# A change to a kernel

A Trainium2 kernel in Tile. Each change is traced through the code before it is run; then its result is given, and at the end why.

## The inputs

From the reference program:

~~~python
D_MODEL = 1024
BATCH = 1
SEQ = 256
DEPTH = 2
PLE_DIM = 256
N_EVEN = (DEPTH + 1) // 2
N_ODD = DEPTH // 2
D_CONV_A = D_MODEL // 2
CONV_A_WIDTH = 3
GDN_HEADS = 4
GDN_DK = D_MODEL // 8
GDN_DV = D_MODEL // 8
GDN_CONV_WIDTH = 4
GDN_CHUNK = 64
DIFF_HEADS = 4
DIFF_DH = D_MODEL // 16
DIFF_QBLK = 128
NUM_BUCKETS = 32
MAX_DISTANCE = 128
D_CONF = D_MODEL // 2
CONF_WIDTH = 31
D_FF = 11 * D_MODEL // 4
N_EXPERTS = 8
TOP_K = 2
D_FF_EXPERT = 7 * D_MODEL // 2
MOE_BLOCK = 256
EPS = 1e-6
EV_WIDTHS = (D_CONV_A, D_CONV_A, D_CONV_A,
             GDN_HEADS * GDN_DK, GDN_HEADS * GDN_DK, GDN_HEADS * GDN_DV,
             GDN_HEADS * GDN_DV, GDN_HEADS, GDN_HEADS)
EV_IN = 3 * D_CONV_A + 2 * GDN_HEADS * GDN_DK + 2 * GDN_HEADS * GDN_DV + 2 * GDN_HEADS
EV_OUT = D_CONV_A + GDN_HEADS * GDN_DV
OD_WIDTHS = (DIFF_HEADS * 2 * DIFF_DH, DIFF_HEADS * 2 * DIFF_DH, DIFF_HEADS * 2 * DIFF_DH, 2 * D_CONF)
OD_IN = 3 * DIFF_HEADS * 2 * DIFF_DH + 2 * D_CONF
~~~

The reference program's inputs, by name, type and shape:

~~~text
x: float32 [1, 256, 1024]
p: float32 [2, 1, 256, 256]
norm_mix_g: float32 [2, 1024]
norm_ffn_g: float32 [2, 1024]
norm_ple_g: float32 [2, 1024]
final_norm_g: float32 [1024]
ev_w_in: float32 [1, 1024, 3592]
ev_conv_a: float32 [1, 3, 512]
ev_gdn_conv: float32 [1, 4, 1536]
ev_gdn_A_log: float32 [1, 4]
ev_gdn_dt_bias: float32 [1, 4]
ev_gdn_norm_g: float32 [1, 128]
ev_w_out: float32 [1, 1024, 1024]
od_w_in: float32 [1, 1024, 2560]
od_lambda: float32 [1, 4, 64]
od_diff_norm_g: float32 [1, 128]
od_conf_dw_w: float32 [1, 31, 512]
od_conf_dw_b: float32 [1, 512]
od_conf_ln_g: float32 [1, 512]
od_conf_ln_b: float32 [1, 512]
od_w_out: float32 [1, 1024, 1024]
rel_bias: float32 [32, 4]
ffn_w_gate_up: float32 [1, 1024, 5632]
ffn_w_down: float32 [1, 2816, 1024]
moe_router: float32 [1, 1024, 8]
moe_w_gate_up: float32 [1, 8, 1024, 7168]
moe_w_down: float32 [1, 8, 3584, 1024]
ple_w_proj: float32 [2, 256, 1024]
ple_w_gate: float32 [2, 1024, 1024]
~~~

## The kernel

This version passes the check below. Parts that the changes do not touch are left out, as marked.

~~~python
import math
from contextlib import ExitStack
import concourse.bass as bass
import concourse.tile as tile
from concourse import mybir
from concourse._compat import with_exitstack
F32 = mybir.dt.float32
F32R = mybir.dt.float32r
I32 = mybir.dt.int32
AF = mybir.ActivationFunctionType
ALU = mybir.AluOpType
AX = mybir.AxisListType
MUL, ADD, SUB, MAX = ALU.mult, ALU.add, ALU.subtract, ALU.max
P = 128
D = 1024
T = 256
NB = 2
KT = D // P
EPS = 1e-6
DFF = 2816
DFE = 3584
NE = 8
LEVELS = (2, 4, 8, 16, 32, 64)
BL = 384
NEG = -1.0e30
LAMBDA_INIT = 0.8 - 0.6 * math.exp(-0.3)
C_ID, C_UPI, C_STR, C_STU, C_LM, C_NM1, C_IO, C_IO8 = 0, 128, 256, 384, 512, 896, 960, 1088
C_N = 1096
# ... lines 29 to 42 left out
    oh = np.zeros((33, BL), np.float32)
# ... lines 44 to 52 left out
_COLUMNS = [("norm_mix_g", "mix"), ("norm_ffn_g", "ffn"), ("norm_ple_g", "ple"), ("ev_conv_a", "conva"), ("ev_gdn_conv", "gconv"),
            ("od_conf_dw_w", "dw"), ("od_conf_dw_b", "cb"), ("od_conf_ln_g", "lng"), ("od_conf_ln_b", "lnb")]
_ROWS = ["ev_gdn_dt_bias", "ev_gdn_A_log", "ev_gdn_norm_g", "od_diff_norm_g", "od_lambda", "final_norm_g"]
_SMALL = [n for n, _ in _COLUMNS] + _ROWS
AT = {"mix": 0, "ffn": 16, "ple": 32, "conva": 48, "gconv": 60, "dw": 108, "cb": 232, "lng": 236, "lnb": 240}
N_COL = 244
N_ROW = (4 + 4 + 128, 128 + 256, 1024)
def pack_small(given):
    import numpy as np
    cols = np.concatenate([np.asarray(given[n]).reshape(-1, P) for n, _ in _COLUMNS], 0)
    row = np.concatenate([np.asarray(given[n]).reshape(1, -1) for n in _ROWS], 1)
    return np.ascontiguousarray(cols.T), row
# ... lines 65 to 69 left out
    ple_w_proj, ple_w_gate, prm_in, row_in, cst_in, oh_in, out, stage=99,
):
    nc = tc.nc
    pe, act, dve, pool, sync = nc.tensor, nc.scalar, nc.vector, nc.gpsimd, nc.sync
    cp = ctx.enter_context(tc.tile_pool(name="cp", bufs=1))
    wr = ctx.enter_context(tc.tile_pool(name="wr", bufs=1))
    gp = ctx.enter_context(tc.tile_pool(name="gp", bufs=1))
    ar = ctx.enter_context(tc.tile_pool(name="ar", bufs=1))
    dr = ctx.enter_context(tc.tile_pool(name="dr", bufs=1, space=bass.MemoryType.DRAM))
    ps = ctx.enter_context(tc.tile_pool(name="ps", bufs=1, space=bass.MemoryType.PSUM))
    def pa(name, shape=(P, 512)):
        return ps.tile(list(shape), F32, tag="a", name=name, bufs=4)
    def s2(name, shape, dt=F32):
        return ar.tile(list(shape), dt, tag="s2", name=name, bufs=S2_BUFS)
    def py(name, shape=(P, 512)):
        return ps.tile(list(shape), F32, tag="y", name=name, bufs=2)
    def pt(name, shape=(P, 512)):
        return ps.tile(list(shape), F32, tag="t", name=name, bufs=2)
    h = cp.tile([P, NB, D], F32, name="h")
    xv = x.rearrange("o (b p) d -> p (o b) d", p=P)
    cst = cp.tile([P, C_N], F32, name="cst")
    prm = cp.tile([P, N_COL], F32, name="prm")
    row = cp.tile([P, N_ROW[0]], F32, name="row")
# ... lines 93 to 98 left out
    ident = cst[:, C_ID : C_ID + P]
# ... lines 100 to 102 left out
    iota = cst[:, C_IO : C_IO + P]
    iota8 = cst[:, C_IO8 : C_IO8 + NE]
    ones = cp.tile([P, P], F32, name="ones")
    pool.memset(ones, 1.0)
    def pcol(name, i):
        at = AT[name] + i
        return prm[:, at : at + 1]
    def wsplit(raw, name):
        n, per = raw.shape[1], math.prod(raw.shape[2:])
        step = max(1, min(n, SPL_COLS // per))
        res = []
        for i in range(0, n, step):
            shape = [P, min(step, n - i)] + list(raw.shape[2:])
            wh = wr.tile(shape, F32R, tag="wh", name=f"h_{name}_{i}", bufs=SPL_BUFS)
            wl = wr.tile(shape, F32R, tag="wl", name=f"l_{name}_{i}", bufs=SPL_BUFS)
            act.copy(wh, raw[:, i : i + step])
            last["wsplit"] = dve.tensor_tensor(wl, raw[:, i : i + step], wh.bitcast(F32), SUB)
            res += [(wh[:, j], wl[:, j]) for j in range(shape[1])]
        return res
    early, last = {}, {}
    def after(*names):
        stack = ExitStack()
        for n in names:
            stack.enter_context(tc.issue_after(last[n].ins))
        return stack
    def wraw(view, shape, name, tag=None):
        raw = early.pop(name, None)
        if raw is None:
            if tag:
                raw = gp.tile([P] + list(shape), F32, tag=tag, name=f"r_{name}", bufs=XT_BUFS)
            else:
                raw = wr.tile([P] + list(shape), F32, tag="raw", name=f"r_{name}", bufs=RAW_BUFS)
            sync.dma_start(raw, view)
        return raw
    def wload(view, shape, name, tag=None):
        return wsplit(wraw(view, shape, name, tag), name)
    def mm(o, a, b, start, stop, shared=False):
        last["mm"] = pe.matmul(o, a, b, start=start, stop=stop, skip_group_check=shared)
    def mm3(o, a, b, start, stop, shared=False):
        mm(o, a[0], b[0], start, False, shared)
        mm(o, a[0], b[1], False, False, shared)
        mm(o, a[1], b[0], False, stop, shared)
    def parts(shape, tag, name, pool_, bufs=1):
        return (pool_.tile(shape, F32R, tag=tag + "h", name=name + "h", bufs=bufs),
                pool_.tile(shape, F32R, tag=tag + "l", name=name + "l", bufs=bufs))
    def split(dst, src, scale=None):
        if scale is None:
            last["high"] = act.copy(dst[0], src)
            last["split"] = dve.tensor_tensor(dst[1], src, dst[0].bitcast(F32), SUB)
        else:
            last["high"] = act.activation(dst[0], src, AF.Copy, scale=scale)
            last["split"] = dve.scalar_tensor_tensor(dst[1], src, scale, dst[0].bitcast(F32), MUL, SUB)
    def sub2(pr, *idx):
        return pr[0][idx], pr[1][idx]
    uid = [0]
    def rsqrt(v, n):
        uid[0] += 1
        y = gp.tile([P, n], F32, tag=f"rq{n}", name=f"rq{uid[0]}", bufs=2)
        t = gp.tile([P, n], F32, tag=f"rt{n}", name=f"rt{uid[0]}", bufs=2)
        dve.tensor_scalar(t.bitcast(I32), v.bitcast(I32), 1, None, ALU.logical_shift_right)
        dve.tensor_scalar(y.bitcast(I32), t.bitcast(I32), -1, 0x5F3759DF, MUL, ADD)
        for _ in range(3):
            dve.scalar_tensor_tensor(t, y, -0.5, y, MUL, MUL)
            dve.tensor_tensor(t, t, v, MUL)
            last["rsqrt"] = dve.scalar_tensor_tensor(y, t, 1.5, y, ADD, MUL)
        return y
    HALF = (slice(0, 512), slice(512, 1024))
    def sum_sq(ss, name, b, i):
        junk = s2(f"jk_{name}{b}{i}", [P, 512])
        act.activation(junk, h[:, b, HALF[i]], AF.Square, accum_out=ss[:, i : i + 1])
    def inv_root(ss, name, n):
        m = gp.tile([P, n], F32, tag=f"ms{n}", name=f"ms_{name}", bufs=2)
        ss = ss.rearrange("q (b i) -> q b i", i=2)
        dve.tensor_tensor(m, ss[:, :, 0], ss[:, :, 1], ADD)
        dve.tensor_scalar(m, m, 1.0 / D, EPS, MUL, ADD)
        return rsqrt(m, n)
    def inv_rms(name, b):
        ss = gp.tile([P, 2], F32, tag="ss", name=f"ss_{name}{b}", bufs=2)
        for i in range(2):
            sum_sq(ss, name, b, i)
        return inv_root(ss, f"{name}{b}", 1)
    def transpose_h(gname, k):
        q = (pt, py)[k // 4](f"nt_{gname}_{k}", (P, 2, T))
        for b in range(NB):
            for j in range(2):
                pe.transpose(q[:, j, b * P : (b + 1) * P], h[:, b, (k + j) * P : (k + j + 1) * P], ident)
        return q
    def late_norm_T(gname):
        xT = parts([P, KT, T], "xT", f"x_{gname}", gp, bufs=XT_BUFS)
        for k in range(0, KT, 2):
            q = transpose_h(gname, k)
            for j in range(2):
                split(sub2(xT, slice(None), k + j), q[:, j, :], scale=pcol(gname[:3], 8 * int(gname[3]) + k + j))
        return xT, [inv_rms(gname, b) for b in range(NB)]
    def spread(r, name):
        q = pt(f"sp_{name}", (P, T))
        for b in range(NB):
            mm(q[:, b * P : (b + 1) * P], r[b].to_broadcast([P, P]), ident, True, True)
        rB = gp.tile([P, T], F32, tag="rB", name=f"rB_{name}")
        act.copy(rB, q)
        return rB, rB[:, None, :].to_broadcast([P, 2, T])
    def tview(w, r0, nr, c0, ncol):
        return w[r0 : r0 + nr, c0 : c0 + ncol].rearrange("(k q) c -> q k c", q=P)
    def proj_T(w, c0, xT, name):
        wt = [wload(tview(w, k * P, 4 * P, c0, 512), (4, 512), f"{name}{k}") for k in (0, 4)]
        banks = [pa(f"{name}a", (P, 2, T)), pa(f"{name}b", (P, 2, T))]
        for k in range(KT):
            for c in range(4):
                mm3(banks[c // 2][:, c % 2, :], sub2(wt[k // 4][k % 4], slice(None), slice(c * P, c * P + P)), sub2(xT, slice(None), k),
                    k == 0 and c % 2 == 0, k == KT - 1, True)
        return banks
    def proj_tok(w, c0, xT, name, kts=KT, alloc=None):
        banks = [(alloc or pa)(f"{name}_{b}") for b in range(NB)]
        for k0 in range(0, kts, 4):
            n = min(4, kts - k0)
            wt = wload(tview(w, k0 * P, n * P, c0, 512), (n, 512), f"{name}{k0}")
            for k in range(k0, k0 + n):
                for b in range(NB):
                    mm3(banks[b], sub2(xT, slice(None), k, slice(b * P, b * P + P)), wt[k - k0], k == 0, k == kts - 1)
        return banks
    def proj4(w, src, name, order, halves=()):
        banks = [[pa(f"{name}_{b}{i}") for i in range(2)] for b in range(NB)]
        for n, k0 in enumerate(order):
            wt = wload(tview(w, k0 * P, 2 * P, 0, D), (2, D), f"{name}{k0}")
            for b in range(NB):
                for k in (0, 1):
                    for i, s in enumerate(HALF):
                        mm3(banks[b][i], src(k0 + k, slice(b * P, b * P + P)), sub2(wt[k], slice(None), s),
                            n == 0 and k == 0, not halves and n == len(order) - 1 and k == 1)
        for i in range(2 if halves else 0):
            wt = wload(tview(w, halves[0] * P, 4 * P, i * 512, 512), (4, 512), f"{name}h{i}")
            for b in range(NB):
                for k in range(4):
                    mm3(banks[b][i], src(halves[0] + k, slice(b * P, b * P + P)), wt[k], False, k == 3)
        return banks
    def of(xT):
        return lambda k, s: sub2(xT, slice(None), k, s)
    def add_proj(w, src, name, order, scale=None):
        for b, qs in enumerate(proj4(w, src, name, order)):
            for q, s in zip(qs, HALF):
                if scale is None:
                    last["h"] = dve.tensor_tensor(h[:, b, s], q, h[:, b, s], ADD)
                else:
                    dve.scalar_tensor_tensor(h[:, b, s], q, scale[b], h[:, b, s], MUL, ADD)
    def ple_T(i, bank):
        pr = wraw(p[i, 0].rearrange("(b q) c -> q b c", q=P), (NB, 256), f"pr{i}")
        pT = (s2(f"pTh{i}", [P, 2, T], F32R), s2(f"pTl{i}", [P, 2, T], F32R))
        q = bank(f"pp{i}", (P, 2, T))
        for k in range(2):
            for b in range(NB):
                pe.transpose(q[:, k, b * P : (b + 1) * P], pr[:, b, k * P : (k + 1) * P], ident)
        split(pT, q)
        return pT
    def ple_proj(i, pT):
        raw = wraw(tview(ple_w_proj[i], 0, 2 * P, 0, D), (2, D), f"pj{i}")
        if i == 0:
            wt = wsplit(raw, f"pj{i}")
            wt = {(k, n): sub2(wt[k], slice(None), HALF[n]) for k in range(2) for n in range(2)}
        else:
            wt = {}
            for k in range(2):
                for n in range(2):
                    wt[k, n] = (s2(f"pwh{i}{k}{n}", [P, 512], F32R), s2(f"pwl{i}{k}{n}", [P, 512], F32R))
                    with after("yh", "yl"):
                        split(wt[k, n], raw[:, k, HALF[n]])
        banks = [[pa(f"pj{i}_{b}{n}") for n in range(2)] for b in range(NB)]
        def product(b, k, n):
            mm3(banks[b][n], sub2(pT, slice(None), k, slice(b * P, b * P + P)), wt[k, n], k == 0, k == 1)
        def copies(b):
            o = [s2(f"pj{i}{b}{n}", [P, 512]) for n in range(2)]
            for q, t in zip(banks[b], o):
                act.copy(t, q)
            return o
        return [lambda b=b, k=k, n=n: product(b, k, n) for b in range(NB) for n in range(2) for k in range(2)], copies
    def ple(i, o, tail=None):
        xT, r = late_norm_T(f"ple{i}")
        banks = proj4(ple_w_gate[i], of(xT), f"pg{i}", (0, 2), (4,))
        def gated(b, n):
            g = s2(f"pg{i}{b}{n}", [P, 512])
            act.activation(g, banks[b][n], AF.Sigmoid, scale=r[b])
            dve.tensor_tensor(g, g, o[b][n], MUL)
            dve.tensor_tensor(h[:, b, HALF[n]], g, h[:, b, HALF[n]], ADD)
        if tail is None:
            for b in range(NB):
                for n in range(2):
                    gated(b, n)
            return
        for n in range(2):
            for b in range(NB):
                gated(b, n)
                tail[0](b, n)
            for b in range(NB):
                tail[1](b, n)
    def layer0_mixer():
        with tc.tile_pool(name="l0", bufs=1) as lp:
            W = ev_w_in[0]
            sm, gB = row[:, 0:8], row[:, 8:136]
            def small(name, shape=(P, NB, 4)):
                return lp.tile(list(shape), F32, name=name)
            def pz(n, name):
                return (py, pt)[n](name, (P, 4, P))
            def col4(t):
                return t[:, :, None].to_broadcast([P, 4, P])
            xT, r = late_norm_T("mix0")
            rB, rB2 = spread(r, "mix0")
            yT = parts([P, KT, T], "xT", "y0", gp, bufs=XT_BUFS)
            gb = [[pa(f"in_og{b}{i}", (P, 260)) for i in range(2)] for b in range(NB)]
            for k0 in range(0, KT, 2):
                wt = wload(tview(W, k0 * P, 2 * P, 3072, 520), (2, 520), f"in_og{k0}")
                for k in (k0, k0 + 1):
                    for b in range(NB):
                        for i in range(2):
                            mm3(gb[b][i], sub2(xT, slice(None), k, slice(b * P, b * P + P)), sub2(wt[k - k0], slice(None), slice(i * 260, i * 260 + 260)),
                                k == 0, k == KT - 1)
            sg = [lp.tile([P, 512], F32, name=f"sg{b}") for b in range(NB)]
            af, bf = small("af"), small("bf")
# ... lines 319 to 375 left out
            def rows(src, n, name):
                q = pz(n, name)
                for hd in range(4):
                    pe.transpose(q[:, hd, :], src(hd, n), ident)
                return q
            def sums(q, dst, name):
                jk = s2(name, [P, 4, P])
                for hd in range(4):
                    act.activation(jk[:, hd, :], q[:, hd, :], AF.Square, accum_out=dst[:, hd : hd + 1])
# ... lines 385 to 387 left out
            for n in range(NB):
                q = rows(kT, n, f"pkt{n}")
                sums(q, nk[:, n], f"jkk{n}")
                krow.append(lp.tile([P, 4, P], F32, name=f"krow{n}"))
# ... lines 392 to 398 left out
            for n in range(NB):
                Ti.append(lp.tile([P, 4, P], F32, name=f"Ti{n}"))
# ... lines 401 to 403 left out
            for n in range(NB):
# ... lines 405 to 410 left out
                tt = lp.tile([P, 4, 64], F32, tag="Ym", name=f"tt{n}", bufs=2)
# ... lines 412 to 417 left out
                act.copy(U[n], pu)
            def pairs(t, b, half):
                return t.rearrange("q u (m two b) -> q (u m) two b", two=2, b=b)[:, :, half, :]
            for lv, b in enumerate(LEVELS):
                last = lv == len(LEVELS) - 1
                for n in range(NB):
# ... lines 424 to 426 left out
                    Ym = lp.tile([P, 4, 64], F32, tag="Ym", name=f"Ym{b}{n}", bufs=2)
# ... lines 428 to 518 left out
            rs = lp.tile([P, T], F32, name="rs")
# ... lines 520 to 534 left out
    def layer0_ffn():
        with tc.tile_pool(name="ffn", bufs=1) as lp:
            W = ffn_w_gate_up[0]
# ... lines 538 to 548 left out
            for c in range(nt // 2):
                wt = []
                for k in (0, 4):
                    raw = wr.tile([P, 4, 2, 256], F32, tag="raw", name=f"r_gu{c}{k}", bufs=RAW_BUFS)
# ... lines 553 to 568 left out
    def spare(e, c, k):
        return ("xTh", "xTl")[(7 * e + c) % 2] if k == 2 and (e, c) < SPARE else None
    def layer1_mixer():
        with tc.tile_pool(name="l1", bufs=1) as lp:
            W = od_w_in[0]
# ... lines 574 to 576 left out
            tb = lp.tile([33, 4], F32, name="tb")
            dve.memset(tb[32:33, :], NEG)
            act.dma_start(tb[0:32, :], rel_bias)
            oh = lp.tile([33, BL], F32, name="oh")
            act.dma_start(oh, oh_in)
            bd = dr.tile([4, P * BL + BL], F32, name="bd")
# ... lines 583 to 593 left out
            row1 = lp.tile([P, N_ROW[1]], F32, name="row1")
            pool.dma_start(row1, row_in[0:1, N_ROW[0] : N_ROW[0] + N_ROW[1]].to_broadcast([P, N_ROW[1]]))
            lv = row1[:, 128:384].rearrange("q (a two c) -> q a two c", a=2, two=2)
            lpr = lp.tile([P, 2, 64], F32, name="lpr")
            dve.tensor_tensor(lpr, lv[:, :, 0, :], lv[:, :, 1, :], MUL)
            le = lp.tile([P, 2], F32, name="le")
            dve.tensor_reduce(le, lpr, AX.X, ADD)
            act.activation(le, le, AF.Exp)
            nlam = lp.tile([P, 1], F32, name="nlam")
            dve.tensor_tensor(nlam, le[:, 1:2], le[:, 0:1], SUB)
            dve.tensor_scalar(nlam, nlam, -LAMBDA_INIT, None, ADD)
            gB = lp.tile([P, P], F32, name="gB1")
            act.mul(gB, row1[:, 0:128], 1.0 - LAMBDA_INIT)
            cg = [lp.tile([P, 2, T], F32, name=f"cg{j}") for j in range(2)]
            cc = [lp.tile([P, 2, T], F32, name=f"cc{j}") for j in range(2)]
# ... lines 609 to 614 left out
            def conformer_conv():
                banks = {}
                for c, first in enumerate(CONV_DVE):
                    for sft in range(first, 31):
                        if sft == first:
                            banks[c] = pa(f"cv{c}", (P, T))
                        if (sft - first) % 4 == 0:
                            dg = lp.tile([P, 4, P], F32, tag="dg", name=f"dg{c}{sft}", bufs=2)
# ... lines 623 to 640 left out
            sso = lp.tile([P, NB, 4], F32, name="sso1")
            for n in range(NB):
                nk = P * (n + 1)
                for hp in (0, 2):
# ... lines 645 to 653 left out
                    nmx = lp.tile([P, 2, 2], F32, tag="nmx", name=f"nmx{n}{hp}", bufs=2)
                    z = lp.tile([P, 2, 2], F32, tag="z", name=f"z{n}{hp}", bufs=2)
# ... lines 656 to 681 left out
            so = lp.tile([P, 8], F32, name="so1")
# ... lines 683 to 705 left out
            var = lp.tile([P, NB], F32, name="var")
# ... lines 707 to 724 left out
    def layer1_moe(pT):
        lp = ctx.enter_context(tc.tile_pool(name="moe", bufs=1))
        wrt = lp.tile([P, KT, NE], F32, name="wrt")
        act.dma_start(wrt, moe_router[0].rearrange("(k q) c -> q k c", q=P))
        products, copies = ple_proj(1, pT)
        xT = gp.tile([P, KT, T], F32, tag="xTh", name="x_ffn1", bufs=XT_BUFS)
        ss = gp.tile([P, NB * 2], F32, name="ss_ffn1")
# ... lines 732 to 738 left out
                    dve.tensor_scalar(xT[:, k + j, :], q[:, j, :], pcol("ffn", 8 + k + j), None, MUL)
                else:
                    last["x"] = act.activation(xT[:, k + j, :], q[:, j, :], AF.Copy, scale=pcol("ffn", 8 + k + j))
        rr = inv_root(ss, "ffn1", NB)
        last["r"] = last["rsqrt"]
        r = [rr[:, b : b + 1] for b in range(NB)]
        def some_products(n):
            for _ in range(n):
                products.pop(0)()
# ... lines 748 to 752 left out
        WG, WD = moe_w_gate_up[0], moe_w_down[0]
        def gate_up_raw(e, c, k):
            raw = wr.tile([P, 2, 2, 512], F32, tag="raw", name=f"r_{e}_{c}_{k}", bufs=RAW_BUFS)
            for j in range(2):
                sync.dma_start(raw[:, :, j, :], tview(WG[e], k * P, 2 * P, j * DFE + c * 512, 512))
            return raw
# ... lines 759 to 763 left out
        hsp = []
        for b in range(NB):
            hsp.append([parts([P, 512], f"hs{b}{i}", f"hs{b}{i}", lp) for i in range(2)])
        def sm(name, shape=(P, NB, NE), dt=F32):
            return lp.tile(list(shape), dt, name=name)
        def split_h(b, i):
            split(hsp[b][i], h[:, b, HALF[i]], scale=r[b])
        def top(name, L):
            m, v, vm, o = sm(name + "m", (P, NB, 1)), sm(name + "v"), sm(name + "vm", (P, NB, 1)), sm(name + "o")
            dve.tensor_reduce(m, L, AX.X, MAX)
            dve.tensor_tensor(v, L, m.to_broadcast([P, NB, NE]), ALU.is_equal)
            dve.tensor_tensor(v, v, iota8[:, None, :].to_broadcast([P, NB, NE]), MUL)
            dve.tensor_reduce(vm, v, AX.X, MAX)
            dve.tensor_tensor(o, v, vm.to_broadcast([P, NB, NE]), ALU.is_equal)
            return m, o
        with after("r", "l0"):
            m1, o1 = top("a", pl)
        L = sm("L")
# ... lines 782 to 788 left out
        pr = py("prk", (P, 2, NE))
# ... lines 790 to 792 left out
        pos = sm("pos")
# ... lines 794 to 801 left out
                    last["oh"] = dve.tensor_scalar(oh[:, b, j, :], iota, pos[:, b, e : e + 1], None, ALU.is_equal)
# ... lines 803 to 830 left out
        cnt, G = sm("cnt", (P, 1), I32), sm("G")
        def gates():
            g1, g2, cmx = sm("g1", (P, NB, 1)), sm("g2", (P, NB, 1)), sm("cmx", (P, 1))
            dve.tensor_tensor(g2, m2, m1, SUB)
            dve.tensor_tensor(g2, g2, rr[:, :, None], MUL)
            act.activation(g2, g2, AF.Exp)
            dve.tensor_scalar(g1, g2, 1.0, None, ADD)
            dve.reciprocal(g1, g1)
            dve.tensor_tensor(g2, g2, g1, MUL)
            dve.tensor_tensor(G, o1, g1.to_broadcast([P, NB, NE]), MUL)
            dve.tensor_tensor(o2, o2, g2.to_broadcast([P, NB, NE]), MUL)
            dve.tensor_tensor(G, G, o2, ADD)
            q = pt("cnt", (P, NE))
            for b in range(NB):
                mm(q, ones, Mk[:, b, :], b == 0, b == NB - 1)
            dve.tensor_reduce(cmx, q, AX.X, MAX)
            dve.tensor_copy(cnt, cmx)
        def gate_up_weights(e, c):
            for k in range(0, KT, 2):
                if (e, c, k) == (0, 0, 0):
                    wt = first_weights
                else:
                    with after("l1", "h1") if (e, c, k) == (0, 0, 2) else ExitStack():
                        wt = wsplit(gate_up_raw(e, c, k), f"{e}_{c}_{k}")
                yield from enumerate(wt, k)
        def gate_up(e, c, xe, mid):
            banks = pa(f"mg{e}{c}"), pa(f"mu{e}{c}")
            xs = slice((e % 2) * P, (e % 2) * P + P)
            for k, wt in gate_up_weights(e, c):
                if k == MID:
                    mid()
                for j in range(2):
                    mm3(banks[j], sub2(xe, slice(None), k, xs), sub2(wt, slice(None), j), k == 0, k == KT - 1)
            sg = s2(f"msg{e}{c}", [P, 512])
            act.activation(sg, banks[0], AF.Silu)
            dve.tensor_tensor(sg, banks[1], sg, MUL)
            return sg
        def h_T(e, c, sg):
            q = pt(f"mt{e}{c}", (P, 4, P))
            for i in range(4):
                pe.transpose(q[:, i, :], sg[:, i * P : (i + 1) * P], ident)
            hT = (s2(f"mhh{e}{c}", [P, 4, P], F32R), s2(f"mhl{e}{c}", [P, 4, P], F32R))
            split(hT, q)
            return hT
        def down(e, c, hT, yb):
            if (e, c) == (NE - 1, 6):
                for half in range(2):
                    wt = wload(tview(WD[e], c * 512, 4 * P, half * 512, 512), (4, 512), f"dl{half}")
                    for k in range(4):
                        mm3(yb[half], sub2(hT, slice(None), k), wt[k], False, k == 3)
                return
            for k in range(0, 4, 2):
                nm = f"d{e}_{c}_{k}"
                wt = wload(tview(WD[e], c * 512 + k * P, 2 * P, 0, D), (2, D), nm, spare(e, c, k))
                for i in range(2):
                    for half in range(2):
                        mm3(yb[half], sub2(hT, slice(None), k + i), sub2(wt[i], slice(None), HALF[half]), c == 0 and k + i == 0, c == 6 and k + i == 3)
        def combine(e, yb, ohT):
            for half in range(2):
                s = slice(half * 512, half * 512 + 512)
                yp = (s2(f"yh{e}{half}", [P, 512], F32R), s2(f"yl{e}{half}", [P, 512], F32R))
                split(yp, yb[half])
                for b in range(NB):
                    q = pt(f"cb{e}{half}{b}")
                    mm(q, ohT[:, e % 2, b, :], yp[0], True, False)
                    mm(q, ohT[:, e % 2, b, :], yp[1], False, True)
                    dve.scalar_tensor_tensor(h[:, b, s], q, G[:, b, e : e + 1], h[:, b, s], MUL, ADD)
        yb, xe, hT = {}, {0: first}, {}
        def back(e, c):
            if c == 0:
                yb[e] = [py(f"y{e}{half}") for half in range(2)]
            down(e, c, hT.pop((e, c)), yb[e])
            if c == 6:
                combine(e, yb[e], xe[e // 2][1])
        prev = None
        for e in range(NE):
            for c in range(7):
                if e % 2 == 1 and c == 3 and e < NE - 1:
                    xe[e // 2 + 1] = gather(e // 2 + 1)
                def mid():
                    if prev:
                        hT[prev] = h_T(*prev, sg)
                    else:
                        some_products(8 - sum(PRODUCTS))
                        pj1.append(copies(1))
                sg = gate_up(e, c, xe[e // 2][0], mid)
                if prev:
                    back(*prev)
                else:
                    with after("wsplit"):
                        gates()
                prev = e, c
        mid()
        back(*prev)
        def more_slots(e, pos, vb, vx):
            oh = vb[:, 0:256].rearrange("q (b c) -> q b c", c=P)
            for b in range(NB):
                dve.tensor_scalar(oh[:, b, :], iota, pos[:, b, e : e + 1], None, ALU.is_equal)
            xe = vx[:, 0:1024].rearrange("q (k c) -> q k c", c=P)
            for k in range(KT):
                q = pt(f"vg{e}{k}")
                n = 0
                for b in range(NB):
                    for part in hsp[b][k // 4]:
                        mm(q[:, :P], part[:, k % 4 * P : (k % 4 + 1) * P].bitcast(F32), oh[:, b], n == 0, n == 3)
                        n += 1
                act.activation(xe[:, k, :], q[:, :P], AF.Copy, scale=pcol("ffn", 8 + k))
            q = pt(f"vq{e}", (P, NB, P))
            for b in range(NB):
                pe.transpose(q[:, b, :], oh[:, b, :], ident)
            ohT = vb[:, 256:512].rearrange("q (b c) -> q b c", c=P)
            act.copy(ohT, q)
            yb = [py(f"vy{e}{half}") for half in range(2)]
            for c in range(7):
                banks = pa(f"vgb{e}{c}"), pa(f"vub{e}{c}")
                for k in range(0, KT, 2):
                    w = gp.tile([P, 2, 2, 512], F32, tag="xTh", name=f"vw{e}{c}{k}", bufs=XT_BUFS)
                    for j in range(2):
                        sync.dma_start(w[:, :, j, :], tview(WG[e], k * P, 2 * P, j * DFE + c * 512, 512))
                    for i in range(2):
                        for j in range(2):
                            mm(banks[j], xe[:, k + i, :], w[:, i, j, :], k + i == 0, k + i == KT - 1)
                sg = vb[:, 512:1024]
                act.activation(sg, banks[0], AF.Silu)
                dve.tensor_tensor(sg, banks[1], sg, MUL)
                q = pt(f"vt{e}{c}", (P, 4, P))
                for i in range(4):
                    pe.transpose(q[:, i, :], sg[:, i * P : (i + 1) * P], ident)
                hT = vb[:, 1024:1536].rearrange("q (b c) -> q b c", c=P)
                act.copy(hT, q)
                for k in range(0, 4, 2):
                    w = gp.tile([P, 2, D], F32, tag="xTh", name=f"vd{e}{c}{k}", bufs=XT_BUFS)
                    sync.dma_start(w, tview(WD[e], c * 512 + k * P, 2 * P, 0, D))
                    for i in range(2):
                        for half in range(2):
                            mm(yb[half], hT[:, k + i, :], w[:, i, half * 512 : half * 512 + 512], c == 0 and k + i == 0, c == 6 and k + i == 3)
            for half in range(2):
                s = slice(half * 512, half * 512 + 512)
                y = vb[:, 1536:2048]
                act.copy(y, yb[half])
                for b in range(NB):
                    q = pt(f"vc{e}{half}{b}")
                    mm(q, ohT[:, b, :], y, True, True)
                    dve.scalar_tensor_tensor(h[:, b, s], q, G[:, b, e : e + 1], h[:, b, s], MUL, ADD)
        if OVERFLOW:
            vb = gp.tile([P, 2048], F32, tag="xTl", name="vb", bufs=XT_BUFS)
            vx = gp.tile([P, 2048], F32, tag="xTl", name="vx", bufs=XT_BUFS)
            over = nc.values_load(cnt[0:1, 0:1], min_val=0, max_val=T)
            with tc.If(over > P):
                pos2 = lp.tile([P, NB, NE], F32, name="pos2")
                dve.tensor_scalar(pos2, pos, -float(P), None, ADD)
                for e in range(NE):
                    more_slots(e, pos2, vb, vx)
        return pj1
    def finish(src):
        ov = out.rearrange("o (b p) d -> p (o b) d", p=P)
        for b in range(NB):
            sync.dma_start(ov[:, b, :], src[:, b, :])
    layer0_mixer()
    if stage == 1:
        return finish(h)
    pj0 = layer0_ffn()
    if stage == 2:
        return finish(h)
    ple(0, pj0)
    if stage == 3:
        return finish(h)
    pT1 = layer1_mixer()
    if stage == 4:
        return finish(h)
    pj1 = layer1_moe(pT1)
    if stage == 5:
        return finish(h)
    if stage == 6:
        ple(1, pj1)
        return finish(h)
    gF = [s2(f"gF{i}", [P, 512]) for i in range(2)]
    for t, s in zip(gF, HALF):
        pool.dma_start(t, row_in[0:1, sum(N_ROW[:2]) + s.start : sum(N_ROW[:2]) + s.stop].to_broadcast([P, 512]))
    ov = out.rearrange("o (b p) d -> p (o b) d", p=P)
    ss = gp.tile([P, NB * 2], F32, name="ss_fin")
    hg = {}
    def times_gain(b, i):
        hg[b, i] = s2(f"hg{b}{i}", [P, 512])
        dve.tensor_tensor(hg[b, i], h[:, b, HALF[i]], gF[i], MUL)
    ple(1, pj1, (times_gain, lambda b, i: sum_sq(ss[:, 2 * b : 2 * b + 2], "fin", b, i)))
    r = inv_root(ss, "fin", NB)
    for b in range(NB):
        for half, s in enumerate(HALF):
            o = s2(f"of{b}{half}", [P, 512])
            if half == 0:
                act.activation(o, hg[b, half], AF.Copy, scale=r[:, b : b + 1])
            else:
                dve.tensor_scalar(o, hg[b, half], r[:, b : b + 1], None, MUL)
            sync.dma_start(ov[:, b, s], o)
OVERFLOW = True
RAW_BUFS = 10
CONV_DVE = (31, 31, 5, 9)
MID = 2
X_DVE = (3, 7)
PRODUCTS = (2,2,0,0)
SPARE = (1, 2)
S2_BUFS = 12
SPL_BUFS = 4
SPL_COLS = 1024
XT_BUFS = 2
_INS = ['x', 'p', 'ev_w_in', 'ev_w_out', 'od_w_in', 'od_w_out', 'rel_bias', 'ffn_w_gate_up', 'ffn_w_down', 'moe_router',
        'moe_w_gate_up', 'moe_w_down', 'ple_w_proj', 'ple_w_gate']
_OUTS = [((1, 256, 1024), 'float32')]
def kernel(**inputs):
# ... lines 1041 to 1044 left out
    from concourse.bass_utils import run_bass_kernel_spmd as _run
    nc = _bacc.Bacc("TRN2", target_bir_lowering=False, num_devices=1)
    arrays, args = {}, []
    given = {name: _np.ascontiguousarray(inputs[name]) for name in _INS}
    given["prm"], given["row"] = pack_small(inputs)
    given["cst"], given["oh"] = shape_constants()
    for name, a in given.items():
        arrays[f"in_{name}_dram"] = a
        args.append(nc.dram_tensor(f"in_{name}_dram", a.shape, _mybir.dt.from_np(a.dtype), kind="ExternalInput").ap())
    for i, (shape, dtype) in enumerate(_OUTS):
        dt = _mybir.dt.from_np(_np.dtype(dtype))
        args.append(nc.dram_tensor(f"out_{i}_dram", shape, dt, kind="ExternalOutput").ap())
# ... lines 1057 to 1062 left out
~~~

## The check

Each version is built for the chip and then run in the instruction-level simulator with its race detector on. The run must end, and the outputs must be finite and agree with the reference within bounds. A version can fail by a data race, a semaphore race, a deadlock, NaN or inf, wrong values, a read of memory that it has not written, or a refusal by the build. The simulator fills memory that was never written with NaN and refuses most reads of bytes that still belong to an earlier tile. Tile gives a tile its slot at its first write; tiles of one tag take their slots in the order in which the code first writes them, while other ready work may be reordered; a deadlock over slots is found when the kernel is built.

## Change 1, to the kernel above

~~~diff
--- before.py
+++ after.py
@@ -187,13 +187,27 @@
             for j in range(2):
                 pe.transpose(q[:, j, b * P : (b + 1) * P], h[:, b, (k + j) * P : (k + j + 1) * P], ident)
         return q
+    def gained(xT, gname, k):
+        q = transpose_h(gname, k)
+        for j in range(2):
+            split(sub2(xT, slice(None), k + j), q[:, j, :], scale=pcol(gname[:3], 8 * int(gname[3]) + k + j))
     def late_norm_T(gname):
         xT = parts([P, KT, T], "xT", f"x_{gname}", gp, bufs=XT_BUFS)
         for k in range(0, KT, 2):
-            q = transpose_h(gname, k)
-            for j in range(2):
-                split(sub2(xT, slice(None), k + j), q[:, j, :], scale=pcol(gname[:3], 8 * int(gname[3]) + k + j))
+            gained(xT, gname, k)
         return xT, [inv_rms(gname, b) for b in range(NB)]
+    def halves_norm_T(gname):
+        xT = parts([P, KT, T], "xT", f"x_{gname}", gp, bufs=XT_BUFS)
+        ss = gp.tile([P, NB * 2], F32, name=f"ss_{gname}")
+        def half_done(i):
+            for k in (4 * i, 4 * i + 2):
+                gained(xT, gname, k)
+            for b in range(NB):
+                sum_sq(ss[:, 2 * b : 2 * b + 2], gname, b, i)
+        def roots():
+            rr = inv_root(ss, gname, NB)
+            return [rr[:, b : b + 1] for b in range(NB)]
+        return xT, half_done, roots
     def spread(r, name):
         q = pt(f"sp_{name}", (P, T))
         for b in range(NB):
@@ -244,55 +258,57 @@
                     last["h"] = dve.tensor_tensor(h[:, b, s], q, h[:, b, s], ADD)
                 else:
                     dve.scalar_tensor_tensor(h[:, b, s], q, scale[b], h[:, b, s], MUL, ADD)
-    def ple_T(i, bank):
-        pr = wraw(p[i, 0].rearrange("(b q) c -> q b c", q=P), (NB, 256), f"pr{i}")
-        pT = (s2(f"pTh{i}", [P, 2, T], F32R), s2(f"pTl{i}", [P, 2, T], F32R))
-        q = bank(f"pp{i}", (P, 2, T))
+    def ple_T(i, bank, mark=""):
+        pr = wraw(p[i, 0].rearrange("(b q) c -> q b c", q=P), (NB, 256), f"pr{i}{mark}")
+        pT = (s2(f"pTh{i}{mark}", [P, 2, T], F32R), s2(f"pTl{i}{mark}", [P, 2, T], F32R))
+        q = bank(f"pp{i}{mark}", (P, 2, T))
         for k in range(2):
             for b in range(NB):
                 pe.transpose(q[:, k, b * P : (b + 1) * P], pr[:, b, k * P : (k + 1) * P], ident)
         split(pT, q)
         return pT
-    def ple_proj(i, pT):
-        raw = wraw(tview(ple_w_proj[i], 0, 2 * P, 0, D), (2, D), f"pj{i}")
+    def ple_proj(i, pT, mark=""):
+        raw = wraw(tview(ple_w_proj[i], 0, 2 * P, 0, D), (2, D), f"pj{i}{mark}")
         if i == 0:
-            wt = wsplit(raw, f"pj{i}")
+            wt = wsplit(raw, f"pj{i}{mark}")
             wt = {(k, n): sub2(wt[k], slice(None), HALF[n]) for k in range(2) for n in range(2)}
         else:
             wt = {}
             for k in range(2):
                 for n in range(2):
-                    wt[k, n] = (s2(f"pwh{i}{k}{n}", [P, 512], F32R), s2(f"pwl{i}{k}{n}", [P, 512], F32R))
-                    with after("yh", "yl"):
+                    wt[k, n] = (s2(f"pwh{i}{k}{n}{mark}", [P, 512], F32R), s2(f"pwl{i}{k}{n}{mark}", [P, 512], F32R))
+                    with (ExitStack() if mark else after("yh", "yl")):
                         split(wt[k, n], raw[:, k, HALF[n]])
-        banks = [[pa(f"pj{i}_{b}{n}") for n in range(2)] for b in range(NB)]
+        banks = [[pa(f"pj{i}_{b}{n}{mark}") for n in range(2)] for b in range(NB)]
         def product(b, k, n):
             mm3(banks[b][n], sub2(pT, slice(None), k, slice(b * P, b * P + P)), wt[k, n], k == 0, k == 1)
         def copies(b):
-            o = [s2(f"pj{i}{b}{n}", [P, 512]) for n in range(2)]
+            o = [s2(f"pj{i}{b}{n}{mark}", [P, 512]) for n in range(2)]
             for q, t in zip(banks[b], o):
                 act.copy(t, q)
             return o
         return [lambda b=b, k=k, n=n: product(b, k, n) for b in range(NB) for n in range(2) for k in range(2)], copies
-    def ple(i, o, tail=None):
-        xT, r = late_norm_T(f"ple{i}")
-        banks = proj4(ple_w_gate[i], of(xT), f"pg{i}", (0, 2), (4,))
+    def ple(i, o, tail=None, mark="", norm=None):
+        xT, r = norm or late_norm_T(f"ple{i}{mark}")
+        banks = proj4(ple_w_gate[i], of(xT), f"pg{i}{mark}", (0, 2), (4,))
         def gated(b, n):
-            g = s2(f"pg{i}{b}{n}", [P, 512])
+            g = s2(f"pg{i}{b}{n}{mark}", [P, 512])
             act.activation(g, banks[b][n], AF.Sigmoid, scale=r[b])
             dve.tensor_tensor(g, g, o[b][n], MUL)
-            dve.tensor_tensor(h[:, b, HALF[n]], g, h[:, b, HALF[n]], ADD)
+            to = h[:, b, HALF[n]] if tail is None else g
+            dve.tensor_tensor(to, g, h[:, b, HALF[n]], ADD)
+            return to
         if tail is None:
             for b in range(NB):
                 for n in range(2):
                     gated(b, n)
             return
         for n in range(2):
-            for b in range(NB):
-                gated(b, n)
-                tail[0](b, n)
-            for b in range(NB):
-                tail[1](b, n)
+            hs = [gated(b, n) for b in range(NB)]
+            for b in range(NB):
+                tail[0](hs[b], b, n)
+            for b in range(NB):
+                tail[1](hs[b], b, n)
     def layer0_mixer():
         with tc.tile_pool(name="l0", bufs=1) as lp:
             W = ev_w_in[0]
@@ -873,35 +889,95 @@
             split(hT, q)
             return hT
         def down(e, c, hT, yb):
-            if (e, c) == (NE - 1, 6):
-                for half in range(2):
-                    wt = wload(tview(WD[e], c * 512, 4 * P, half * 512, 512), (4, 512), f"dl{half}")
-                    for k in range(4):
-                        mm3(yb[half], sub2(hT, slice(None), k), wt[k], False, k == 3)
-                return
             for k in range(0, 4, 2):
                 nm = f"d{e}_{c}_{k}"
                 wt = wload(tview(WD[e], c * 512 + k * P, 2 * P, 0, D), (2, D), nm, spare(e, c, k))
                 for i in range(2):
                     for half in range(2):
                         mm3(yb[half], sub2(hT, slice(None), k + i), sub2(wt[i], slice(None), HALF[half]), c == 0 and k + i == 0, c == 6 and k + i == 3)
-        def combine(e, yb, ohT):
-            for half in range(2):
-                s = slice(half * 512, half * 512 + 512)
-                yp = (s2(f"yh{e}{half}", [P, 512], F32R), s2(f"yl{e}{half}", [P, 512], F32R))
-                split(yp, yb[half])
-                for b in range(NB):
-                    q = pt(f"cb{e}{half}{b}")
-                    mm(q, ohT[:, e % 2, b, :], yp[0], True, False)
-                    mm(q, ohT[:, e % 2, b, :], yp[1], False, True)
-                    dve.scalar_tensor_tensor(h[:, b, s], q, G[:, b, e : e + 1], h[:, b, s], MUL, ADD)
+        def combine(e, yb, ohT, half):
+            s = slice(half * 512, half * 512 + 512)
+            yp = (s2(f"yh{e}{half}", [P, 512], F32R), s2(f"yl{e}{half}", [P, 512], F32R))
+            split(yp, yb[half])
+            for b in range(NB):
+                q = pt(f"cb{e}{half}{b}")
+                mm(q, ohT[:, e % 2, b, :], yp[0], True, False)
+                mm(q, ohT[:, e % 2, b, :], yp[1], False, True)
+                dve.scalar_tensor_tensor(h[:, b, s], q, G[:, b, e : e + 1], h[:, b, s], MUL, ADD)
         yb, xe, hT = {}, {0: first}, {}
         def back(e, c):
             if c == 0:
                 yb[e] = [py(f"y{e}{half}") for half in range(2)]
+            if (e, c) == (NE - 1, 6):
+                part = hT.pop((e, c))
+                for half in range(2):
+                    wt = wload(tview(WD[e], c * 512, 4 * P, half * 512, 512), (4, 512), f"dl{half}")
+                    for k in range(4):
+                        mm3(yb[e][half], sub2(part, slice(None), k), wt[k], False, k == 3)
+                    combine(e, yb[e], xe[e // 2][1], half)
+                    last_norm[1](half)
+                return
             down(e, c, hT.pop((e, c)), yb[e])
             if c == 6:
-                combine(e, yb[e], xe[e // 2][1])
+                for half in range(2):
+                    combine(e, yb[e], xe[e // 2][1], half)
+        def more_slots(e, pos):
+            oh, ohT = s2(f"voh{e}", [P, NB, P]), s2(f"vot{e}", [P, NB, P])
+            for b in range(NB):
+                dve.tensor_scalar(oh[:, b, :], iota, pos[:, b, e : e + 1], None, ALU.is_equal)
+            xe = gp.tile([P, KT, P], F32, tag="xTl", name=f"vx{e}", bufs=XT_BUFS)
+            for k in range(KT):
+                q = pt(f"vg{e}{k}")
+                n = 0
+                for b in range(NB):
+                    for part in hsp[b][k // 4]:
+                        mm(q[:, :P], part[:, k % 4 * P : (k % 4 + 1) * P].bitcast(F32), oh[:, b], n == 0, n == 3)
+                        n += 1
+                act.activation(xe[:, k, :], q[:, :P], AF.Copy, scale=pcol("ffn", 8 + k))
+            q = pt(f"vq{e}", (P, NB, P))
+            for b in range(NB):
+                pe.transpose(q[:, b, :], oh[:, b, :], ident)
+            act.copy(ohT, q)
+            yb = [py(f"vy{e}{half}") for half in range(2)]
+            for c in range(7):
+                banks = pa(f"vgb{e}{c}"), pa(f"vub{e}{c}")
+                for k in range(0, KT, 2):
+                    w = gp.tile([P, 2, 2, 512], F32, tag="xTh", name=f"vw{e}{c}{k}", bufs=XT_BUFS)
+                    for j in range(2):
+                        sync.dma_start(w[:, :, j, :], tview(WG[e], k * P, 2 * P, j * DFE + c * 512, 512))
+                    for i in range(2):
+                        for j in range(2):
+                            mm(banks[j], xe[:, k + i, :], w[:, i, j, :], k + i == 0, k + i == KT - 1)
+                sg = s2(f"vs{e}{c}", [P, 512])
+                act.activation(sg, banks[0], AF.Silu)
+                dve.tensor_tensor(sg, banks[1], sg, MUL)
+                q = pt(f"vt{e}{c}", (P, 4, P))
+                for i in range(4):
+                    pe.transpose(q[:, i, :], sg[:, i * P : (i + 1) * P], ident)
+                hT = s2(f"vh{e}{c}", [P, 4, P])
+                act.copy(hT, q)
+                for k in range(0, 4, 2):
+                    w = gp.tile([P, 2, D], F32, tag="xTh", name=f"vd{e}{c}{k}", bufs=XT_BUFS)
+                    sync.dma_start(w, tview(WD[e], c * 512 + k * P, 2 * P, 0, D))
+                    for i in range(2):
+                        for half in range(2):
+                            mm(yb[half], hT[:, k + i, :], w[:, i, half * 512 : half * 512 + 512], c == 0 and k + i == 0, c == 6 and k + i == 3)
+            for half in range(2):
+                s = slice(half * 512, half * 512 + 512)
+                y = s2(f"vy{e}{half}", [P, 512])
+                act.copy(y, yb[half])
+                for b in range(NB):
+                    q = pt(f"vc{e}{half}{b}")
+                    mm(q, ohT[:, b, :], y, True, True)
+                    dve.scalar_tensor_tensor(h[:, b, s], q, G[:, b, e : e + 1], h[:, b, s], MUL, ADD)
+        def overflow():
+            over = nc.values_load(cnt[0:1, 0:1], min_val=0, max_val=T)
+            def more():
+                pos2 = lp.tile([P, NB, NE], F32, name="pos2")
+                dve.tensor_scalar(pos2, pos, -float(P), None, ADD)
+                for e in range(NE):
+                    more_slots(e, pos2)
+            return over > P, more
         prev = None
         for e in range(NE):
             for c in range(7):
@@ -921,67 +997,9 @@
                         gates()
                 prev = e, c
         mid()
+        last_norm = halves_norm_T("ple1")
         back(*prev)
-        def more_slots(e, pos, vb, vx):
-            oh = vb[:, 0:256].rearrange("q (b c) -> q b c", c=P)
-            for b in range(NB):
-                dve.tensor_scalar(oh[:, b, :], iota, pos[:, b, e : e + 1], None, ALU.is_equal)
-            xe = vx[:, 0:1024].rearrange("q (k c) -> q k c", c=P)
-            for k in range(KT):
-                q = pt(f"vg{e}{k}")
-                n = 0
-                for b in range(NB):
-                    for part in hsp[b][k // 4]:
-                        mm(q[:, :P], part[:, k % 4 * P : (k % 4 + 1) * P].bitcast(F32), oh[:, b], n == 0, n == 3)
-                        n += 1
-                act.activation(xe[:, k, :], q[:, :P], AF.Copy, scale=pcol("ffn", 8 + k))
-            q = pt(f"vq{e}", (P, NB, P))
-            for b in range(NB):
-                pe.transpose(q[:, b, :], oh[:, b, :], ident)
-            ohT = vb[:, 256:512].rearrange("q (b c) -> q b c", c=P)
-            act.copy(ohT, q)
-            yb = [py(f"vy{e}{half}") for half in range(2)]
-            for c in range(7):
-                banks = pa(f"vgb{e}{c}"), pa(f"vub{e}{c}")
-                for k in range(0, KT, 2):
-                    w = gp.tile([P, 2, 2, 512], F32, tag="xTh", name=f"vw{e}{c}{k}", bufs=XT_BUFS)
-                    for j in range(2):
-                        sync.dma_start(w[:, :, j, :], tview(WG[e], k * P, 2 * P, j * DFE + c * 512, 512))
-                    for i in range(2):
-                        for j in range(2):
-                            mm(banks[j], xe[:, k + i, :], w[:, i, j, :], k + i == 0, k + i == KT - 1)
-                sg = vb[:, 512:1024]
-                act.activation(sg, banks[0], AF.Silu)
-                dve.tensor_tensor(sg, banks[1], sg, MUL)
-                q = pt(f"vt{e}{c}", (P, 4, P))
-                for i in range(4):
-                    pe.transpose(q[:, i, :], sg[:, i * P : (i + 1) * P], ident)
-                hT = vb[:, 1024:1536].rearrange("q (b c) -> q b c", c=P)
-                act.copy(hT, q)
-                for k in range(0, 4, 2):
-                    w = gp.tile([P, 2, D], F32, tag="xTh", name=f"vd{e}{c}{k}", bufs=XT_BUFS)
-                    sync.dma_start(w, tview(WD[e], c * 512 + k * P, 2 * P, 0, D))
-                    for i in range(2):
-                        for half in range(2):
-                            mm(yb[half], hT[:, k + i, :], w[:, i, half * 512 : half * 512 + 512], c == 0 and k + i == 0, c == 6 and k + i == 3)
-            for half in range(2):
-                s = slice(half * 512, half * 512 + 512)
-                y = vb[:, 1536:2048]
-                act.copy(y, yb[half])
-                for b in range(NB):
-                    q = pt(f"vc{e}{half}{b}")
-                    mm(q, ohT[:, b, :], y, True, True)
-                    dve.scalar_tensor_tensor(h[:, b, s], q, G[:, b, e : e + 1], h[:, b, s], MUL, ADD)
-        if OVERFLOW:
-            vb = gp.tile([P, 2048], F32, tag="xTl", name="vb", bufs=XT_BUFS)
-            vx = gp.tile([P, 2048], F32, tag="xTl", name="vx", bufs=XT_BUFS)
-            over = nc.values_load(cnt[0:1, 0:1], min_val=0, max_val=T)
-            with tc.If(over > P):
-                pos2 = lp.tile([P, NB, NE], F32, name="pos2")
-                dve.tensor_scalar(pos2, pos, -float(P), None, ADD)
-                for e in range(NE):
-                    more_slots(e, pos2, vb, vx)
-        return pj1
+        return pj1, (last_norm[0], last_norm[2]()), overflow
     def finish(src):
         ov = out.rearrange("o (b p) d -> p (o b) d", p=P)
         for b in range(NB):
@@ -998,31 +1016,44 @@
     pT1 = layer1_mixer()
     if stage == 4:
         return finish(h)
-    pj1 = layer1_moe(pT1)
+    pj1, norm1, overflow = layer1_moe(pT1)
     if stage == 5:
         return finish(h)
     if stage == 6:
-        ple(1, pj1)
+        ple(1, pj1, norm=norm1)
         return finish(h)
     gF = [s2(f"gF{i}", [P, 512]) for i in range(2)]
     for t, s in zip(gF, HALF):
         pool.dma_start(t, row_in[0:1, sum(N_ROW[:2]) + s.start : sum(N_ROW[:2]) + s.stop].to_broadcast([P, 512]))
     ov = out.rearrange("o (b p) d -> p (o b) d", p=P)
-    ss = gp.tile([P, NB * 2], F32, name="ss_fin")
-    hg = {}
-    def times_gain(b, i):
-        hg[b, i] = s2(f"hg{b}{i}", [P, 512])
-        dve.tensor_tensor(hg[b, i], h[:, b, HALF[i]], gF[i], MUL)
-    ple(1, pj1, (times_gain, lambda b, i: sum_sq(ss[:, 2 * b : 2 * b + 2], "fin", b, i)))
-    r = inv_root(ss, "fin", NB)
-    for b in range(NB):
-        for half, s in enumerate(HALF):
-            o = s2(f"of{b}{half}", [P, 512])
-            if half == 0:
-                act.activation(o, hg[b, half], AF.Copy, scale=r[:, b : b + 1])
-            else:
-                dve.tensor_scalar(o, hg[b, half], r[:, b : b + 1], None, MUL)
-            sync.dma_start(ov[:, b, s], o)
+    def last_part(pj, mark="", norm=None):
+        ss = gp.tile([P, NB * 2], F32, tag="ss_fin", name=f"ss_fin{mark}")
+        hg = {}
+        def times_gain(x, b, i):
+            hg[b, i] = s2(f"hg{b}{i}{mark}", [P, 512])
+            dve.tensor_tensor(hg[b, i], x, gF[i], MUL)
+        def square(x, b, i):
+            junk = s2(f"jk_fin{b}{i}{mark}", [P, 512])
+            act.activation(junk, x, AF.Square, accum_out=ss[:, 2 * b + i : 2 * b + i + 1])
+        ple(1, pj, (times_gain, square), mark, norm)
+        r = inv_root(ss, f"fin{mark}", NB)
+        for b in range(NB):
+            for half, s in enumerate(HALF):
+                o = hg[b, half]
+                if half == 0:
+                    act.activation(o, o, AF.Copy, scale=r[:, b : b + 1])
+                else:
+                    dve.tensor_scalar(o, o, r[:, b : b + 1], None, MUL)
+                sync.dma_start(ov[:, b, s], o)
+    last_part(pj1, norm=norm1)
+    if OVERFLOW:
+        over, more = overflow()
+        with tc.If(over):
+            more()
+            products, copies = ple_proj(1, ple_T(1, pt, "v"), "v")
+            for product in products:
+                product()
+            last_part([copies(b) for b in range(NB)], "v")
 OVERFLOW = True
 RAW_BUFS = 10
 CONV_DVE = (31, 31, 5, 9)
~~~

### Trace

1. Hunks in order.
- `gained`, `late_norm_T`, `halves_norm_T`: the norm body is factored out. The new form has tags xTh/xTl, a 4-column `ss_ple1`, and k chosen per half.
- `ple_T`, `ple_proj`: a `mark` suffix on names; `after("yh","yl")` is skipped when marked.
- `ple`: takes `norm`; with a tail the sum goes to `g`, not `h`; both gates come before both tails.
- `down`, `combine`, `back`: the last chunk is moved into `back`, with combine and norm per half (tags y, t, s2, wh/wl).
- `more_slots`, `overflow`: moved earlier in the code; `vb` scratch becomes s2 tiles, `vx` a per-expert xTl tile.
- end of `layer1_moe`: `halves_norm_T("ple1")` before the last `back`; three values returned.
- tail: `last_part`, run once always and once more inside `tc.If`.

2. Is `last_norm` bound when it is read? `back` reads `last_norm[1]` only at `(NE - 1, 6)`. The loop's last trip, e=7 c=6, calls `back(7,5)`. Only the call after the loop is `back(7,6)`, and `last_norm = halves_norm_T("ple1")` stands just above it. The tuple is (xT, half_done, roots), so [1] takes a half number and [2]() gives the scales. Bound and indexed correctly.

3. Does `half_done(0)` see finished h columns? `combine(7, ..., 0)` updates h[:, b, 0:512] for b=0,1. Then `for k in (4 * i, 4 * i + 2)` gives k=0,2, and the transposes read blocks 0..3, columns 0 to 511. `sum_sq(..., b, 0)` reads HALF[0]. For i=1, k=4,6 read columns 512 to 1023 after combine of half 1. The four `ss` columns 2b+i are all written before `roots()` adds them as "(b i)". Every byte is written before its read.

4. PSUM tags y and t, two slots each. When `back(7,6)` begins, y holds y70 and y71. Could the transposes ask for a y slot too early? `(pt, py)[k // 4]` gives t for k=0,2, so half 0 needs none. After half 1, `split(yp, yb[half])` is the last read of y71, and y70 ended earlier; k=4 and k=6 then take the two y slots. Tag t sees cb700, cb710, nt_0, nt_2, cb701, cb711, each read soon after its write by an instruction needing nothing later. No cycle. The y71 group was left open by the earlier chunks while other banks start groups. The Trainium skill, on PSUM, confines a starting matmul's bit clearing to its own 2 KiB bank on the quadrants written, so y71 keeps its sums.

5. Matmul flags of the moved chunk: `False, k == 3`, as in the removed block. c=0 started the banks. `wload` with shape (4,512) has step 1024//512 = 2, so there are two pairs of wh/wl per half; SPL_BUFS is 4. The products of half 0 free them and depend on nothing of half 1.

6. Tags xTh/xTl, two slots each. The ple1 parts are first written during `back(7,6)`. `gather` is left out, so the tags of xe are not printed; the last gate_up that reads xe[3] is issued before this point and waits on nothing later. `spare` stops at (e,c) < (1,2), so its tiles are finished. Inside the If, `vx{e}` uses one xTl slot at a time and the weights cycle xTh; the ple1 parts finished with the gate products. [P,8,128] fp32 is 4 KiB, below the 8 KiB that xT already needs. No slot is requested before its owner can finish.

7. s2, 12 slots, first `last_part`. Live at entry: gF 2 (read again in the If) and the copies 4, making 6. For n=0: g00 and g10 give 8, hg00 and hg10 at most 10, one junk 11. The `square` calls end both g tiles and the multiplies end o[b][0]. For n=1: gF 2, o[b][1] 2, hg 2, g 2 make 8, then hg 2 and junk 1 again make 11. The output is made in place in hg, so no `of` tile is needed. Within 12.

8. s2 inside the If. `more_slots` holds gF 2, voh, vot, vs, vh or vy: under 12. Then `ple_T` takes 2 and the marked `ple_proj` takes 4 pairs = 8: gF 2 + 2 + 8 = 12, exactly full. Does the next request close a cycle? It is `copies(0)`, which comes after `for product in products: product()`. The eight products need only the four tag a banks, pT and wt, so they finish and free ten slots. Then copies 4 + gF 2 repeat step 7, with the norm's junk below that peak. It closes without a spare slot, but it closes.

9. Tag a, four banks. The first pass runs proj4 with four banks, all read by `gated`. The If uses vgb/vub, then four pj banks read by the copies, then four gate banks. Each set ends before the next is needed.

10. Are scales kept alive? rq2 has two slots: ffn1's rr (last read in gates and split_h), ple1's rr, then fin's r. The third needs ffn1's slot, free since early in the experts. The If's r follows ple1's rr, last read by the sigmoid. `inv_rms` with "ple1v" uses rq1, whose two results fit two slots. `gname[:3]` and `int(gname[3])` still read "ple" and 1.

11. Does the result without overflow stay right? `to` is g with a tail, so g = gate*o + h, multiplied by gF and squared; h itself is not needed afterwards. Leaving h untouched is also what the branch requires: it adds the extra experts to h and recomputes the norm and projection, giving the whole output again.

12. Duplicate names: `py(f"vy{e}{half}")` and `s2(f"vy{e}{half}")` share a name across two pools. Does that collide? The starting code, which builds, has `sm("cnt", ...)` and `pt("cnt", ...)`, also one name in SBUF and PSUM. The other repeated tiles carry "v". `early.pop` gets "pr1v" and "pj1v", so new loads are made.

13. Operands: in-place `act.activation(o, o, AF.Copy, scale=...)` and `tensor_scalar` use equal fp32 views in SBUF. `accum_out` is one [P,1] column. The moved matmuls of `more_slots` keep fp32 operands, with `hsp` bitcast. The `moe` pool is entered on `ctx`, so `pos2`, `G`, `hsp` and `cnt` remain valid in the closure. Legal.

14. `out` is written by both passes from the sync queue. The Trainium skill, on DMA, says two DMAs through one engine are not ordered in completion. Could the two writes race? Only if the branch runs, with an expert above 128 of 256 tokens; 512 assignments over 8 experts average 64. Tile also derives the waits between write pairs and keeps the branch a discrete unit after its earlier work. No printed line shows the branch taken or this pair left unordered.

15. Weighing: no certain fault was found. The riskiest new allocation is the exact 12 s2 slots in the branch, closed by the product loop ending before the copies; the riskiest new access is the early transposes of h, closed by `combine` of the same half above `last_norm[1](half)`. The repeated write of `out` is the remaining doubt, conditional on an unlikely branch. The forecast is a pass.

Verdict before the run: it passes the check (chance of passing: 85 in 100).

### Result

The version passed the check.

## Why change 1 passed

A near version deadlocked:

~~~text
DeadlockException: Deadlock detected!
Tile h_6_1_4_0_15887 (needed by I-15889, InstTensorCopy from kernel.py::118) is waiting for a slot of tag 'wh' of pool 'wr' (bufs=4); all of that tag's slots are held by h_6_1_0_0_15832, h_6_1_0_1_15836, h_6_1_2_0_15855, h_6_1_2_1_15859.
Tile voh0_12315 (needed by I-12312, BassTileConditionalBlock from kernel.py::956) is waiting for a slot of tag 's2' of pool 'ar' (bufs=12); only 6 of that tag's slots are held (by msg60_12227, ohT3_11522, pj100_5523, pj101_5524, pj110_5566, pj111_5567), but this control-flow block can't start until as many are free as its body uses.
[cut]
~~~

From that version to this one (the hunks that bear on the fault; 8 others are left out):

~~~diff
--- before.py
+++ after.py
@@ -954,9 +973,10 @@
         def overflow():
             over = nc.values_load(cnt[0:1, 0:1], min_val=0, max_val=T)
-            with tc.If(over > P):
+            def more():
                 pos2 = lp.tile([P, NB, NE], F32, name="pos2")
                 dve.tensor_scalar(pos2, pos, -float(P), None, ADD)
                 for e in range(NE):
                     more_slots(e, pos2)
+            return over > P, more
         prev = None
         for e in range(NE):
@@ -977,9 +997,8 @@
                         gates()
                 prev = e, c
-                if OVERFLOW and (e, c) == OVER_AT:
-                    overflow()
         mid()
+        last_norm = halves_norm_T("ple1")
         back(*prev)
-        return pj1
+        return pj1, (last_norm[0], last_norm[2]()), overflow
     def finish(src):
         ov = out.rearrange("o (b p) d -> p (o b) d", p=P)
@@ -1008,21 +1027,33 @@
         pool.dma_start(t, row_in[0:1, sum(N_ROW[:2]) + s.start : sum(N_ROW[:2]) + s.stop].to_broadcast([P, 512]))
     ov = out.rearrange("o (b p) d -> p (o b) d", p=P)
-    ss = gp.tile([P, NB * 2], F32, name="ss_fin")
-    hg = {}
-    def times_gain(b, i):
-        hg[b, i] = s2(f"hg{b}{i}", [P, 512])
-        dve.tensor_tensor(hg[b, i], h[:, b, HALF[i]], gF[i], MUL)
-    ple(1, pj1, (times_gain, lambda b, i: sum_sq(ss[:, 2 * b : 2 * b + 2], "fin", b, i)))
-    r = inv_root(ss, "fin", NB)
-    for b in range(NB):
-        for half, s in enumerate(HALF):
-            o = s2(f"of{b}{half}", [P, 512])
-            if half == 0:
-                act.activation(o, hg[b, half], AF.Copy, scale=r[:, b : b + 1])
-            else:
-                dve.tensor_scalar(o, hg[b, half], r[:, b : b + 1], None, MUL)
-            sync.dma_start(ov[:, b, s], o)
+    def last_part(pj, mark="", norm=None):
+        ss = gp.tile([P, NB * 2], F32, tag="ss_fin", name=f"ss_fin{mark}")
+        hg = {}
+        def times_gain(x, b, i):
+            hg[b, i] = s2(f"hg{b}{i}{mark}", [P, 512])
+            dve.tensor_tensor(hg[b, i], x, gF[i], MUL)
+        def square(x, b, i):
+            junk = s2(f"jk_fin{b}{i}{mark}", [P, 512])
+            act.activation(junk, x, AF.Square, accum_out=ss[:, 2 * b + i : 2 * b + i + 1])
+        ple(1, pj, (times_gain, square), mark, norm)
+        r = inv_root(ss, f"fin{mark}", NB)
+        for b in range(NB):
+            for half, s in enumerate(HALF):
+                o = hg[b, half]
+                if half == 0:
+                    act.activation(o, o, AF.Copy, scale=r[:, b : b + 1])
+                else:
+                    dve.tensor_scalar(o, o, r[:, b : b + 1], None, MUL)
+                sync.dma_start(ov[:, b, s], o)
+    last_part(pj1, norm=norm1)
+    if OVERFLOW:
+        over, more = overflow()
+        with tc.If(over):
+            more()
+            products, copies = ple_proj(1, ple_T(1, pt, "v"), "v")
+            for product in products:
+                product()
+            last_part([copies(b) for b in range(NB)], "v")
 OVERFLOW = True
-OVER_AT = (6, 0)
 RAW_BUFS = 10
 CONV_DVE = (31, 31, 5, 9)
~~~

The likeliest place to break is the entry to the overflow branch. Its body now takes s2 tiles for `more_slots`, the projection and `last_part`, and s2 has 12 slots.

The message states the rule: the `BassTileConditionalBlock` "can't start until as many are free as its body uses".

The near version called `overflow()` inside the expert loop, at `OVER_AT = (6, 0)`. Six s2 slots were held there: `msg60`, `ohT3` and four pj1 copies. `msg60` ends with `h_T(*prev, sg)`, which `mid()` issues in the next `gate_up`, after the block. `ohT3` waits for the combine, and the copies wait for the final gates. So work behind the block had to free slots that the block needed. The `wh` wait on `h_6_1_4_0` is likely the same stall seen from (6,1). The body's exact count is not printed.

This version returns `over > P, more` and enters `with tc.If(over):` only after `last_part(pj1, norm=norm1)`. By then the sg, ohT, copies, g and hg tiles have all their readers in earlier code. Of the traced tiles only the two gF tiles, read again inside, remain: 10 of 12 slots can come free without anything behind the block. The build accepted this. Whether the branch body ran is not shown.

On a chip. No chip run of this version is shown, and a pass in the simulator leaves that open.

The trace in hindsight. The forecast was right. One detail of step 4 is false: the tiles are named `cb{e}{half}{b}`, so tag t sees cb700, cb701, nt_0, nt_2, cb710, cb711. Each is still read soon after its write, so the step's conclusion stands. Steps 7 and 8 decided it: recounted, `last_part` needs at most 11 of 12 s2 slots (9 when each copy is counted as ended by its gate multiply, which is coded before the hg tiles), and the marked projection at 2 gF + 2 pT + 8 weights = 12, with the products before `copies(0)`. Step 8 tested slot turnover inside the branch but not the entry rule that the message states, so the main risk of moving the block was closed only in part. The pass settles the build doubts: slots of y, t, s2 and rq2, and the repeated name in step 12. Step 14's doubt about two writes of `out` stays open if the branch was not taken (not run, as far as printed). Step 6 leans on the unprinted `gather`.

To carry over. When a Tile conditional block is moved, list the slots of each tag its body uses that are still held at its entry, and check that, apart from the slots held by tiles the body itself uses, as many as it needs can come free without work coded after the block.
